# A change to a kernel

A Trainium2 kernel in raw Bass for eight cores. Each change is traced through the code before it is run; then its result is given, and at the end why.

## The inputs

From the reference program:

~~~python
D_MODEL = 1024
BATCH = 16
SEQ = 256
DEPTH = 1
DEC_BATCH = 8
DEC_SEQ = 1024
GRID_W = 64
CHUNK = 64
EPS = 1e-6
N_MOD = 9
D_FF = 2816
GLA_HEADS = 4
GLA_DK = 128
GLA_DV = 256
GLA_LOWRANK = 16
GLA_TAU = 16.0
GLA_QK = GLA_HEADS * GLA_DK
GLA_V = GLA_HEADS * GLA_DV
SSD_HEADS = 16
SSD_HEAD_DIM = 64
SSD_GROUPS = 2
SSD_STATE = 128
SSD_INNER = SSD_HEADS * SSD_HEAD_DIM
SSD_BC = SSD_GROUPS * SSD_STATE
SSD_CONV_DIM = SSD_INNER + 2 * SSD_BC
CONV_K = 3
D_MIX = GLA_V + SSD_INNER
IN_SIZES = (GLA_QK, GLA_QK, GLA_V, GLA_V, GLA_LOWRANK, GLA_LOWRANK,
            SSD_INNER, SSD_CONV_DIM, SSD_HEADS, SSD_HEADS)
N_IN = sum(IN_SIZES)
def setup_inputs(seed: int = 0) -> dict:
    key = jax.random.key(seed)
    ks = jax.random.split(key, 32)
    f32 = jnp.float32
    nrm = lambda k, shape, scale: jax.random.normal(k, shape, f32) * scale
    dt0 = jnp.exp(jax.random.uniform(ks[20], (DEPTH, 2, SSD_HEADS), f32,
                                     math.log(1e-3), math.log(1e-1)))
    return {
        'x_prompt': nrm(ks[0], (BATCH, SEQ, D_MODEL), 1.0),
        'x_sample': nrm(ks[1], (DEC_BATCH, DEC_SEQ, D_MODEL), 1.0),
        'state_gla': nrm(ks[2], (DEC_BATCH, DEPTH, 2, GLA_HEADS, GLA_DK, GLA_DV), 1.0),
        'state_ssd': nrm(ks[3], (DEC_BATCH, DEPTH, 2, SSD_HEADS, SSD_HEAD_DIM, SSD_STATE), 0.1),
        'c': nrm(ks[4], (DEC_BATCH, D_MODEL), 1.0),
        'c_ctx': nrm(ks[5], (D_MODEL,), 1.0),
        'norm_ffn1': 1.0 + nrm(ks[6], (DEPTH, D_MODEL), 0.02),
        'norm_mix': 1.0 + nrm(ks[7], (DEPTH, D_MODEL), 0.02),
        'norm_ffn2': 1.0 + nrm(ks[8], (DEPTH, D_MODEL), 0.02),
        'w_mod': nrm(ks[9], (DEPTH, D_MODEL, N_MOD * D_MODEL), 0.5 * D_MODEL ** -0.5),
        'b_mod': nrm(ks[10], (DEPTH, N_MOD * D_MODEL), 0.02),
        'ffn1_w_in': nrm(ks[11], (DEPTH, D_MODEL, 2 * D_FF), D_MODEL ** -0.5),
        'ffn1_w_out': nrm(ks[12], (DEPTH, D_FF, D_MODEL), D_FF ** -0.5),
        'ffn2_w_in': nrm(ks[13], (DEPTH, D_MODEL, 2 * D_FF), D_MODEL ** -0.5),
        'ffn2_w_out': nrm(ks[14], (DEPTH, D_FF, D_MODEL), D_FF ** -0.5),
        'w_in': nrm(ks[15], (DEPTH, D_MODEL, N_IN), D_MODEL ** -0.5),
        'gla_w_a2': nrm(ks[16], (DEPTH, 2, GLA_LOWRANK, GLA_QK), GLA_LOWRANK ** -0.5),
        'gla_b_a': nrm(ks[17], (DEPTH, 2, GLA_QK), 0.1),
        'gla_norm_w': 1.0 + nrm(ks[18], (DEPTH, GLA_DV), 0.02),
        'conv_w': nrm(ks[19], (DEPTH, CONV_K, CONV_K, SSD_CONV_DIM), 1.0 / CONV_K),
        'conv_b': nrm(ks[21], (DEPTH, SSD_CONV_DIM), 0.02),
        'dt_bias': dt0 + jnp.log(-jnp.expm1(-dt0)),
        'a_log': jnp.log(jax.random.uniform(ks[22], (DEPTH, 2, SSD_HEADS), f32, 1.0, 16.0)),
        'd_skip': 1.0 + nrm(ks[23], (DEPTH, SSD_HEADS), 0.1),
        'ssd_norm_w': 1.0 + nrm(ks[24], (DEPTH, SSD_INNER), 0.02),
        'w_out': nrm(ks[25], (DEPTH, D_MIX, D_MODEL), D_MIX ** -0.5),
        'final_norm': 1.0 + nrm(ks[26], (D_MODEL,), 0.02),
    }
~~~

## The kernel

This version passes the check below. Parts that the changes do not touch are left out, as marked.

~~~python
import contextlib
import numpy as np
import concourse.bass as bass
import concourse.mybir as mybir
from concourse.bass_utils import run_bass_kernel_spmd
F32 = mybir.dt.float32
BF16 = mybir.dt.bfloat16
AF = mybir.ActivationFunctionType
ALU = mybir.AluOpType
D = 1024
TOK = 1536
NCH = 12
# ... lines 13 to 18 left out
class Signals:
# ... lines 20 to 30 left out
    def inc(self, name, *key):
        return self._up(1, name, key)
    def dma(self, name, *key):
        return self._up(16, name, key)
    def at(self, name, *key):
        value = self.table[(name,) + key] if self.table else 1
        return self._sem(name), value
# ... lines 38 to 45 left out
    def take(self, b, kind, *key):
        before = self.last.get(b)
        self.last[b] = (kind,) + key
        self.noted[(kind,) + key] = b
        if before is None:
            return []
        name = self.freed[before[0]]
        sem, value = self.sig.at(name, *before[1:])
        if self.known.get(name, 0) >= value:
            return []
        self.known[name] = value
        return [(sem, value)]
    def ap(self, b):
        return self.ps[:, b * 512:(b + 1) * 512]
    def of(self, kind, *key):
        return self.ap(self.table[(kind,) + key] if self.table else 0)
# ... lines 62 to 64 left out
    def take(self, nelem, dt, align=512):
        self.off = (self.off + align - 1) // align * align
        o = self.base + self.off
        self.off += nelem * _esize(dt)
        assert self.off <= self.size, (self.off, self.size)
        return view(self.sb, o, nelem, dt)
# ... lines 71 to 92 left out
def program(table):
    nc = bass.Bass("TRN2", target_bir_lowering=False)
    def din(name, shape):
        return nc.dram_tensor(name, list(shape), F32, kind="ExternalInput").ap()
    def dout(name, shape):
        return nc.dram_tensor(name, list(shape), F32, kind="ExternalOutput").ap()
# ... lines 99 to 122 left out
    with contextlib.ExitStack() as es:
        sb = es.enter_context(nc.sbuf_tensor("SB", [128, SB_BYTES // 4], F32))
        ps = es.enter_context(nc.psum_tensor("PS", [128, 4096], F32))
        sig = Signals(nc, es, table.get("signals", {}))
        at, inc, dma = sig.at, sig.inc, sig.dma
        banks = Banks(ps, sig, table.get("banks", {}), {
            "rt": "cols", "mod": "modT", "x0": "xT0", "x1": "xT1", "ss": "rs_ln", "g": "sgt", "u": "actT", "o": "xres",
            "row": "bcT", "af": "afT", "dtp": "dt_raw", "q": "qT", "k": "kT", "kt": "kit", "vr": "rs",
            "gate": "gate_e", "d1": "Ek", "cF": "cF", "cB": "comb", "kv": "Sg", "po": "og",
            "ot": "oT", "xc": "pad", "cv": "xc", "xt0": "xtok0", "xt1": "xtok1", "bt": "btok", "cum": "cumS", "cb": "CB",
            "sin": "Sinit", "rec": "Srec", "sout": "stg", "bb": "eL", "yin": "yadd", "byf": "t1", "byb": "t2",
# ... lines 134 to 139 left out
        identF = cst[:, 0:128]
# ... lines 141 to 162 left out
        ARENA = SB_BYTES - arena0
# ... lines 164 to 174 left out
            def take(self, key, until):
                i = self.turn % NSLOT
                self.turn += 1
                before, self.until[i] = self.until[i], until
                self.noted[key] = i
                return i, ([at(*before)] if before else [])
            def of(self, key, k, ncol):
                i = self.past[key] if self.past else 0
                return view(sb, slot_off[i], k * ncol, BF16).rearrange("p (k c) -> p k c", k=k)
# ... lines 184 to 186 left out
        MA = Room(sb, arena0, ARENA)
        MM = Room(sb, o_mm, 20480)
# ... lines 189 to 194 left out
        dsk_bc = bcT[:, 1280:1296]
# ... lines 196 to 204 left out
        class Mix:
            def __init__(self, w, T0, NT, seqs, v, is2d):
# ... lines 207 to 263 left out
                self.padv = MA.take(6 * self.PADN, BF16).rearrange("p (j t) -> p j t", j=6)
                MM.off = 0
                self.Ss = [[MM.take(512, F32) for _ in range(2)] for _ in seqs]
                self.SM = MM.take(2 * 4 * NCK * 8, F32).rearrange("p (d k c h) -> p d k c h", d=2, k=4, c=NCK)
                MM_ph = MM.off
                self.diag = [[MM.take(128, BF16, 256) for _ in range(9)] for _ in range(2)]
                MA.off = MA_scan
# ... lines 271 to 284 stand in the diff
                self.rsd = MM.take(NCK, F32, 256)
                self.T_yn = [MM.take(512, BF16) for _ in range(2)]
                self.units = [(c, d, half) for c in range(NCK) for d in range(2) for half in range(2)]
            def tok(self, tl):
                return slice(self.T0 + tl * 512, self.T0 + (tl + 1) * 512)
            def chunk(self, c):
                return slice(self.T0 + c * 128, self.T0 + (c + 1) * 128)
# ... lines 292 to 307 left out
            def scan_chunk(self, si, d, i):
                cs = self.seqs[si][0]
# ... lines 310 to 314 left out
            def first(self, d, c):
                return any(init == "zero" and c == (cs[0] if d == 0 else cs[-1]) for cs, init, _ in self.seqs)
            def steps(self, i):
# ... lines 318 to 328 stand in the diff
        bc3 = lambda a: a.unsqueeze(2).to_broadcast([128, 8, 64])
        f128 = lambda a: a.rearrange("p (c f) -> p c f", f=128)
        f256 = lambda a: a.rearrange("p (c f) -> p c f", f=256)
        f8 = lambda a: a.rearrange("p (c h) -> p c h", h=8)
# ... lines 333 to 335 left out
        def pe_prog(e):
            def begin(kind, *key, bank=None):
                b = banks.next() if bank is None else bank
                for w in banks.take(b, kind, *key):
                    e.wait_ge(*w)
                return banks.ap(b)
# ... lines 342 to 492 left out
            def ssd(M, g):
# ... lines 494 to 522 left out
                BT, CT = M.xcBC[:, 0, :], M.xcBC[:, 1, :]
                n8 = NCK * 8
                for d in range(2):
                    cl = slice(d * 16 + 8 * g, d * 16 + 8 * g + 8)
                    bk = begin("cum", w, g, d)
                    if g == 0 and d == 0:
                        e.wait_ge(*at("dtal", w))
# ... lines 530 to 532 left out
                for c4 in range(NCK // 4):
                    bk = begin("cb", w, g, c4)
                    for cc in range(4):
                        o = slice((c4 * 4 + cc) * 128, (c4 * 4 + cc + 1) * 128)
                        ins = e.matmul(bk[:, cc * 128:(cc + 1) * 128], BT[:, o], CT[:, o], start=True, stop=True)
                    ins.then_inc(*inc("f_cb", w, g, c4))
                for si, (cs, init, oidx) in enumerate(M.seqs):
                    for d in range(2):
                        if init == "load":
# ... lines 542 to 553 stand in the diff
                    bb = begin("bb", w, g, u, bank=M.units.index(u) % 2)
                    e.matmul(bb.rearrange("p (h t) -> p h t", h=4), identB, negm[d], start=True, stop=False)
                    for h4 in range(4):
                        o_ = bb[:, h4 * 128:(h4 + 1) * 128]
                        e.matmul(o_, M.dtah[:, c, c0 + h4:c0 + h4 + 1].to_broadcast([128, 128]), TRIb[d],
                                 start=False, stop=False)
# ... lines 560 to 608 stand in the diff
                    for g in range(2):
                        bt = begin("yt%d" % g, w, c).bitcast(BF16)
# ... lines 611 to 620 left out
            e.transpose(bk[:, 128:248], rtB[0:120, :], identF[0:120, 0:120]).then_inc(*inc("f_rt"))
# ... lines 622 to 663 left out
        def act_prog(e):
# ... lines 665 to 675 left out
            def norm_mod(i):
                for t in range(3):
# ... lines 678 to 680 left out
                    for k in range(8):
                        e.wait_ge(*at("tm", i, t, k))
                        e.activation(hT[:, k, t * 512:(t + 1) * 512], tmp[(t * 8 + k) % 3], AF.Identity,
                                     bias=modT[:, 3 * i * 8 + k, grp(t):grp(t) + 1],
                                     scale=sclT[:, i, k, grp(t):grp(t) + 1]).then_inc(*inc("hT", i, t, k))
# ... lines 686 to 696 left out
            def gla(M, h):
# ... lines 698 to 729 left out
                for i in range(M.nstep):
                    for si, d, c, on in M.steps(i):
                        if M.first(d, c):
                            continue
                        if i == 0:
                            e.wait_ge(*at("wst", w, h, d))
                            e.wait_ge(*at("sg_ld%d" % d, w, h))
                            scale = M.egref(d, c)
                        else:
                            e.wait_ge(*at("Sg", w, h, si, d, i - 1))
                            scale = M.wst[:, d, c:c + 1]
# ... lines 741 to 757 left out
            def ssd(M, g):
# ... lines 759 to 765 left out
                for j in range(6):
                    ci = M.conv_channel(g, j)
                    for tl in range(NTL):
                        e.wait_ge(*at("f_cv", w, g, j, tl))
                        e.activation(M.xc(j)[:, tl * 512:(tl + 1) * 512], banks.of("cv", w, g, j, tl), AF.Silu,
                                     bias=colsB[:, 108 + ci:109 + ci]).then_inc(*inc("xc", w, g, j, tl))
                for c in range(1, NCK, 2):
                    e.wait_ge(*at("f_xt1", w, g, c))
                    e.copy(M.x_tok[:, c, :], banks.of("xt1", w, g, c).bitcast(BF16)[:, 0:512]) \
                        .then_inc(*inc("xtok1", w, g, c))
                n8 = NCK * 8
                for d in range(2):
                    bk = banks.of("cum", w, g, d)
                    e.wait_ge(*at("ncum", w, g, d))
                    e.activation(M.SM[:, d, 1], f8(bk[:, 0:n8]), AF.Exp)
                    e.activation(M.SM[:, d, 2], f8(bk[:, n8:2 * n8]), AF.Exp).then_inc(*inc("wend", w, g, d))
                    e.activation(M.SM[:, d, 3], f8(bk[:, 2 * n8:3 * n8]), AF.Exp).then_inc(*inc("cumS", w, g, d))
# ... lines 783 to 821 stand in the diff
                e.wait_ge(*at("f_x1", c))
                e.copy(xT[:, 4:8, c * 128:(c + 1) * 128],
# ... lines 824 to 828 left out
            e.activation(a_bc, a_bc, AF.Exp).then_inc(*inc("aexp"))
            for M in MIX:
                w = M.w
                e.wait_ge(*at("dt_raw", w))
# ... lines 833 to 838 stand in the diff
                    ssd(M, g)
                e.wait_ge(*at("sst", w))
                e.activation(M.sst, M.sst, AF.Ln, bias=EPS, scale=1.0 / 1024).then_inc(*inc("sln", w))
                e.wait_ge(*at("sln", w))
                e.activation(M.rsd, M.sst, AF.Exp, scale=-0.5).then_inc(*inc("rsd", w))
# ... lines 844 to 864 left out
        def dve_prog(e):
# ... lines 866 to 912 left out
            def gla(M, h):
                w, NCK, NTL = M.w, M.NCK, M.NTL
                def split(d, c4):
                    cs, lf = slice(c4 * 4, c4 * 4 + 4), M.T_l[(d * (NCK // 4) + c4) % 2]
# ... lines 917 to 928 left out
                for d in range(2):
                    for c4 in range(NCK // 4):
                        n = d * (NCK // 4) + c4
                        Eq, Ek, cs = M.T_Eq[n % 2], M.T_Ek[n % 2], slice(c4 * 4, c4 * 4 + 4)
# ... lines 933 to 948 left out
                for c4 in range(NCK // 4):
                    cs = slice(c4 * 4, c4 * 4 + 4)
# ... lines 951 to 961 left out
                for i in range(M.nstep):
                    for si, d, c, on in M.steps(i):
                        if not on:
                            continue
                        S, kv = M.Sg[si][d], banks.of("kv", w, h, si, d, i)[:, 0:256]
# ... lines 967 to 969 left out
                        else:
                            scale = M.egref(d, c) if i == 0 else M.wst[:, d, c:c + 1]
# ... lines 972 to 987 left out
            def ssd(M, g):
# ... lines 989 to 1007 left out
                for c4 in range(NCK // 4):
                    e.wait_ge(*at("f_bt", w, g, c4))
                    e.tensor_copy(M.B_tok[:, c4 * 4:c4 * 4 + 4, :],
                                  f128(banks.of("bt", w, g, c4).bitcast(BF16)[:, 0:512])).then_inc(*inc("btok", w, g, c4))
                n8 = NCK * 8
# ... lines 1013 to 1020 stand in the diff
                    for d in range(2):
                        if init == "zero":
                            e.memset(M.Ss[si][d], 0.0).then_inc(*inc("Szero", w, g, si, d))
# ... lines 1024 to 1098 stand in the diff
                e.tensor_tensor(M.sst, M.ssacc[:, 0:NCK], M.ssacc[:, NCK:2 * NCK], ALU.add).then_inc(*inc("sst", w))
                e.wait_ge(*at("rsd", w))
                for c in range(NCK):
                    for g in range(2):
                        if c > 0:
                            e.wait_ge(*at("f_yt%d" % g, w, c - 1))
                        e.scalar_tensor_tensor(M.T_yn[g], M.yz[g][:, c, :], M.rsd[:, c:c + 1],
                                               snw_bc[:, g * 512:(g + 1) * 512], ALU.mult, ALU.mult).then_inc(*inc("yn", w, c, g))
# ... lines 1107 to 1131 left out
            for n, (lo, hi) in enumerate(((0, 512), (512, 1024), (1024, 1360))):
                e.wait_ge(*at("f_row", n))
                e.tensor_copy(bcT[:, lo:hi], banks.of("row", n)[:, 0:hi - lo]).then_inc(*inc("bcT", n))
            e.wait_ge(*at("aexp"))
            e.tensor_scalar(a_bc, a_bc, -1.0, None, ALU.mult).then_inc(*inc("a_bc"))
            for d in range(2):
                e.tensor_scalar(negm[d], TRI[d].unsqueeze(1).to_broadcast([128, 4, 128]), -1.0, 30000.0, ALU.add, ALU.mult)
            for M in MIX:
                w, NCK = M.w, M.NCK
                for d in range(2):
                    for tl in range(M.NTL):
                        e.wait_ge(*at("f_af", w, d, tl))
                        e.tensor_copy(M.afT[d][0:16, tl * 512:(tl + 1) * 512], banks.of("af", w, d, tl)[0:16, :]) \
                            .then_inc(*inc("afT", w, d, tl))
                c32 = lambda a: a.unsqueeze(1).to_broadcast([128, NCK, 32])
                e.wait_ge(*at("f_dtp", w))
                e.tensor_tensor(M.dt, banks.of("dtp", w)[:, 0:NCK * 32].rearrange("p (c h) -> p c h", h=32), c32(dtb_bc),
                                ALU.add).then_inc(*inc("dt_raw", w))
                e.wait_ge(*at("dt", w))
                e.tensor_tensor(M.dta, M.dt, c32(a_bc), ALU.mult).then_inc(*inc("dta", w))
                e.wait_ge(*at("dta", w))
# ... lines 1153 to 1158 stand in the diff
                    ssd(M, g)
                ssd_out(M)
            norm_scale(2)
# ... lines 1162 to 1168 left out
        def pool_prog(e):
            def load(key, k, pieces, until):
# ... lines 1171 to 1176 left out
                for p in pieces:
                    n = p.shape[1]
                    e.dma_start(out=sv[:, :, o:o + n], in_=p.rearrange("(k p) c -> p k c", p=128)) \
                        .then_inc(*dma("slot%d" % i, key))
# ... lines 1181 to 1183 left out
            def ffn(i):
# ... lines 1185 to 1188 left out
                    if mod_after_in(i, b):
                        mod(mod_after_in(i, b))
                for m in range(8):
# ... lines 1192 to 1197 stand in the diff
                    load(("wo", M.w, part, blk), nk, [w_out[row0:row0 + nk * 128, blk * ncol:(blk + 1) * ncol]],
                         ("f_o", 1, M.w, part, (blk + 1) * (ncol // 128) - 1, M.NTL - 1))
            def gate_weight(M, h):
# ... lines 1201 to 1208 left out
            for M in MIX:
# ... lines 1210 to 1224 left out
                        wout(M, h, h * 256, 2)
                for g in range(2):
                    load(("X", w, g), 8, [w_in[:, 4128 + g * 512:4128 + (g + 1) * 512]], ("f_xc", w, g, 3, NTL - 1))
# ... lines 1228 to 1234 stand in the diff
            e.dma_start(out=rtA[0:120, :], in_=rt[0:120, :]).then_inc(*dma("consts", 1))
            e.dma_start(out=rtB[0:120, :], in_=rt[120:240, :]).then_inc(*dma("consts", 2))
            for c in range(NCH):
# ... lines 1238 to 1240 left out
                e.dma_start(out=stage[c % 2], in_=xin[c * 128:(c + 1) * 128, :]).then_inc(*dma("x%d" % (c % 2), c))
            e.wait_ge(*at("hT", 1, 2, 7))
            for n, (lo, src) in enumerate(((0, gnw), (256, snw), (1280, dsk), (1296, dtb), (1328, alog))):
                e.dma_start(out=rowtab[0:1, lo:lo + src.shape[1]], in_=src).then_inc(*dma("rows", n))
            for M in MIX:
                w = M.w
                for h in range(4):
                    for si, (cs, init, oidx) in enumerate(M.seqs):
                        for d in range(2):
                            if init == "load":
                                e.wait_ge(*at("comb", w, h, M.NCK // 4 - 1))
                                e.dma_start(out=M.Sg[si][d], in_=sg_in[d, h]).then_inc(*dma("sg_ld%d" % d, w, h))
                    for si, (cs, init, oidx) in enumerate(M.seqs):
                        for d in range(2):
                            if oidx is not None:
                                e.wait_ge(*at("Sfin", w, h, si, d))
                                e.dma_start(out=nsg_out[oidx, d, h], in_=M.Sg[si][d]).then_inc(*dma("nsg", w, h, si, d))
                for g in range(2):
# ... lines 1259 to 1267 stand in the diff
                        for d in range(2):
                            if oidx is not None:
# ... lines 1270 to 1276 stand in the diff
                e.dma_start(out=y_out[c * 128:(c + 1) * 128, :], in_=stage[c % 2]).then_inc(*dma("y%d" % (c % 2), c))
            e.wait_ge(*at("nsg", 0, 3, 1, 1))
            e.wait_ge(*at("nss", 0, 1, 1, 1, 3))
# ... lines 1280 to 1288 left out
def build():
    _, table = program({})
    nc, _ = program(table)
# ... lines 1292 to 1331 left out
def kernel(**inputs):
# ... lines 1333 to 1341 left out
    nss = np.zeros((16, 1, 2, 16, 64, 128), np.float32)
# ... lines 1343 to 1350 left out
~~~

## The check

Each version is built for the chip and then run in the instruction-level simulator with its race detector on. The run must end, and the outputs must be finite and agree with the reference within bounds. A version can fail by a data race, a semaphore race, a deadlock, NaN or inf, wrong values, a read of memory that it has not written, or a refusal by the build. The simulator fills memory that was never written with NaN and refuses most reads of bytes that still belong to an earlier tile. The race detector takes semaphore waits and drains, with what follows from them, as order. Queue order serves between TensorE's matmuls and transposes, except in the row-tile case below; on another engine it does not order a compute instruction's write after an earlier compute instruction's read, whatever the distance. It also counts as data races, when nothing orders them, two engines on one PSUM bank and 32-partition quadrant, reads included; two matmuls from different row tiles of one tiling mode into one bank and quadrant; and two Pool instructions in which different Q7 cores both read or both write the same 16 partitions, the cores being counted from each operand's start partition. A wait on an engine's compute instruction covers its earlier compute instructions. Most reads of SBUF or PSUM bytes last written under another tensor's name are refused, padding included.

## Change 1, to the kernel above

~~~diff
--- before.py
+++ after.py
@@ -271,14 +271,17 @@
                 self.Sstore = [c3(512) for _ in range(2)]
                 self.CB = c3(128, F32)
                 self.T_t1 = [MA.take(512, F32) for _ in range(2)]
-                self.T_t2 = MA.take(512, F32)
-                self.T_zs = MA.take(512, F32)
+                self.T_t2 = [MA.take(512, F32) for _ in range(2)]
                 self.T_junk = MA.take(512, F32)
                 MM.off = MM_ph
-                MM.take(1024, F32)
-                self.T_eL = [MM.take(128, F32) for _ in range(4)]
-                self.T_scr = [MM.take(128, BF16) for _ in range(4)]
-                self.T_xw = [MM.take(512, BF16) for _ in range(2)]
+                self.T_eL = [MM.take(512, F32).rearrange("p (h t) -> p h t", h=4) for _ in range(2)]
+                self.T_scr = [MM.take(512, BF16).rearrange("p (h t) -> p h t", h=4) for _ in range(2)]
+                self.T_xw = [[MM.take(512, BF16) for _ in range(2)] for _ in seqs]
+                spare = MM if is2d else MA
+                self.T_xd = spare.take(512, F32)
+                self.T_zs = [spare.take(512, F32) for _ in range(2)]
+                self.T_stg = [[] if is2d else [MA.take(512, F32) for _ in range(2)] for _ in seqs]
+                self.T_sin = [self.T_junk, self.T_t1[0]]
                 MA.off, MM.off = MA_ssd, 0
                 self.yT = MA.take(8 * NT, BF16).rearrange("p (j t) -> p j t", j=8)
                 self.sst = MM.take(NCK, F32, 256)
@@ -318,11 +321,10 @@
                 for si, (cs, init, oidx) in enumerate(self.seqs):
                     for d in range(2):
                         yield si, d, self.scan_chunk(si, d, i), init == "zero" or i < len(cs) - 1
-            def deferred(self, ui):
-                if ui < max(self.nstep - 1, 7) or ui % 4 != 3:
-                    return []
-                first = 0 if ui - 4 < max(self.nstep - 1, 7) else ui // 4
-                return list(range(first, ui // 4 + 1))
+            def out_slot(self, c):
+                return max(4 * c + 3, self.nstep - 1 + 2 * c)
+            def at_slot(self, ui, after):
+                return [c for c in range(self.NCK) if self.out_slot(c) + after == ui]
         MIX = [Mix(0, 0, 512, [([0, 1], "zero", 0), ([2, 3], "zero", 1)], 0, False),
                Mix(1, 512, 1024, [(list(range(8)), "load", None)], 1, True)]
         v3 = lambda a: a.rearrange("p (h q) -> p h q", h=8)
@@ -542,12 +544,12 @@
                             e.wait_ge(*at("ss_ld%d" % d, w, g))
                             bk = begin("sin", w, g, si, d)
                             for q in range(4):
-                                ins = e.transpose(bk[:, q * 128:(q + 1) * 128], M.T_junk[:, q * 128:(q + 1) * 128], identF)
+                                ins = e.transpose(bk[:, q * 128:(q + 1) * 128], M.T_sin[d][:, q * 128:(q + 1) * 128], identF)
                             ins.then_inc(*inc("f_sin", w, g, si, d))
                 misc = [0]
                 def next_misc():
                     misc[0] += 1
-                    return 2 + (misc[0] - 1) % 2
+                    return (2, 3, 7)[misc[0] % 3]
                 def st_A(u):
                     c, d, half = u
                     c0 = d * 16 + 8 * g + 4 * half
@@ -560,49 +562,57 @@
                         ins = e.matmul(o_, M.dtal[:, c, c0 + h4:c0 + h4 + 1].to_broadcast([128, 128]), TRIb[d],
                                        start=False, stop=(h4 == 3))
                     ins.then_inc(*inc("f_bb", w, g, u))
-                def st_C(c):
-                    gc = slice(c * 128, (c + 1) * 128)
-                    for d, kind in ((0, "byf"), (1, "byb")):
-                        e.wait_ge(*at("Sst", w, g, d, c))
-                        e.matmul(begin(kind, w, g, c, bank=next_misc()), CT[:, gc], M.Sstore[d][:, c, :],
-                                 start=True, stop=True).then_inc(*inc("f_" + kind, w, g, c))
+                def gate_z(c):
                     if c == 0:
                         e.wait_ge(*slots.landed(("Z", w, g)))
                     sZ = slots.of(("Z", w, g), 8, 512)
                     bz = begin("bz", w, g, c, bank=next_misc())
                     acc(bz, [(hT[:, k, M.chunk(c)], sZ[:, k, :]) for k in range(8)]).then_inc(*inc("f_bz", w, g, c))
+                def from_states(c):
+                    gc = slice(c * 128, (c + 1) * 128)
+                    for d, kind in ((1, "byb"), (0, "byf")):
+                        e.wait_ge(*at("Sst", w, g, d, c))
+                        e.matmul(begin(kind, w, g, c, bank=next_misc()), CT[:, gc], M.Sstore[d][:, c, :],
+                                 start=True, stop=True).then_inc(*inc("f_" + kind, w, g, c))
+                def recur(i):
+                    for si, d, c, on in M.steps(i):
+                        if on:
+                            e.wait_ge(*at("xw", w, g, si, d, i))
+                            e.matmul(begin("rec", w, g, si, d, i, bank=next_misc()), M.B_tok[:, c, :], M.T_xw[si][d],
+                                     start=True, stop=True).then_inc(*inc("f_rec", w, g, si, d, i))
+                def states_out():
+                    for si, (cs, init, oidx) in enumerate(M.seqs):
+                        for d in range(2):
+                            if oidx is not None:
+                                e.wait_ge(*at("Srec", w, g, si, d, M.nstep - 1))
+                                bk = begin("sout", w, g, si, d, bank=next_misc())
+                                for q in range(4):
+                                    ins = e.transpose(bk[:, q * 128:(q + 1) * 128], M.Ss[si][d][:, q * 128:(q + 1) * 128],
+                                                      identF)
+                                ins.then_inc(*inc("f_sout", w, g, si, d))
                 st_A(M.units[0])
+                st_A(M.units[1])
                 for ui, u in enumerate(M.units):
                     c, d, half = u
-                    if ui + 1 < len(M.units):
-                        st_A(M.units[ui + 1])
-                    if half == 0:
-                        yin = begin("yin", w, g, c, d, bank=4 + 2 * (c % 2) + d)
+                    if ui < M.nstep:
+                        recur(ui)
+                    if ui + 2 < len(M.units):
+                        st_A(M.units[ui + 2])
+                    for c_ in M.at_slot(ui, 0):
+                        gate_z(c_)
+                    if ui == 5:
+                        states_out()
+                    if ui % 4 == 0:
+                        yin = begin("yin", w, g, c, bank=4 + c % 3)
+                    e.wait_ge(*at("scr", w, g, u))
                     for h4 in range(4):
                         hh = half * 4 + h4
-                        e.wait_ge(*at("scr", w, g, u, h4))
-                        ins = e.matmul(yin[:, hh * 64:(hh + 1) * 64], M.T_scr[h4], M.x_tok[:, c, hh * 64:(hh + 1) * 64],
-                                       start=True, stop=True)
-                        ins.then_inc(*inc("f_scr", w, g, u, h4))
-                    if ui < M.nstep:
-                        for si, d_, c_, on in M.steps(ui):
-                            if on:
-                                e.wait_ge(*at("xw", w, g, si, d_, ui))
-                                e.matmul(begin("rec", w, g, si, d_, ui, bank=next_misc()), M.B_tok[:, c_, :],
-                                         M.T_xw[d_], start=True, stop=True) \
-                                    .then_inc(*inc("f_rec", w, g, si, d_, ui))
-                    if ui == M.nstep - 1:
-                        for si, (cs, init, oidx) in enumerate(M.seqs):
-                            for d_ in range(2):
-                                if oidx is not None:
-                                    e.wait_ge(*at("Srec", w, g, si, d_, M.nstep - 1))
-                                    bk = begin("sout", w, g, si, d_, bank=next_misc())
-                                    for q in range(4):
-                                        ins = e.transpose(bk[:, q * 128:(q + 1) * 128],
-                                                          M.Ss[si][d_][:, q * 128:(q + 1) * 128], identF)
-                                    ins.then_inc(*inc("f_sout", w, g, si, d_))
-                    for c_ in M.deferred(ui):
-                        st_C(c_)
+                        ins = e.matmul(yin[:, hh * 64:(hh + 1) * 64], M.T_scr[ui % 2][:, h4, :],
+                                       M.x_tok[:, c, hh * 64:(hh + 1) * 64],
+                                       start=(d == 0 and hh == 0), stop=(d == 1 and hh == 7))
+                    ins.then_inc(*inc("f_scr", w, g, u))
+                    for c_ in M.at_slot(ui, 0):
+                        from_states(c_)
             def ssd_out(M):
                 w = M.w
                 for c in range(M.NCK):
@@ -783,39 +793,40 @@
                 for c4 in range(NCK // 4):
                     e.wait_ge(*at("f_cb", w, g, c4))
                     e.copy(M.CB[:, c4 * 4:c4 * 4 + 4, :], f128(banks.of("cb", w, g, c4))).then_inc(*inc("CB", w, g, c4))
-                def st_C(c):
-                    e.wait_ge(*at("f_bz", w, g, c))
-                    if c > 0:
-                        e.wait_ge(*at("yz", w, g, c - 1))
-                    e.activation(M.T_zs, banks.of("bz", w, g, c), AF.Tanh, scale=0.5).then_inc(*inc("tz", w, g, c))
-                    e.wait_ge(*at("yz", w, g, c))
-                    o = g * NCK + c
-                    if c == 0 and M.seqs[0][2] is not None:
-                        e.wait_ge(*at("nss", w, g, len(M.seqs) - 1, 1, 3))
-                    e.activation(M.T_junk, M.yz[g][:, c, :], AF.Square, accum_out=M.ssacc[:, o:o + 1]) \
-                        .then_inc(*inc("ssq", w, g, c))
-                for ui, u in enumerate(M.units):
+                def exps(ui, u):
                     c, d, half = u
+                    e.wait_ge(*at("f_bb", w, g, u))
+                    if ui >= 2:
+                        e.wait_ge(*at("scr", w, g, M.units[ui - 2]))
                     for h4 in range(4):
                         hh = half * 4 + h4
-                        if h4 == 0:
-                            e.wait_ge(*at("f_bb", w, g, u))
-                        if ui > 0:
-                            e.wait_ge(*at("scr", w, g, M.units[ui - 1], h4))
-                        ins = e.activation(M.T_eL[h4], banks.of("bb", w, g, u)[:, h4 * 128:(h4 + 1) * 128], AF.Exp,
-                                           bias=M.SM[:, d, 0, c, hh:hh + 1])
-                        ins.then_inc(*(inc("eL", w, g, u) if h4 == 3 else inc("eLh", w, g, u, h4)))
+                        ins = e.activation(M.T_eL[ui % 2][:, h4, :], banks.of("bb", w, g, u)[:, h4 * 128:(h4 + 1) * 128],
+                                           AF.Exp, bias=M.SM[:, d, 0, c, hh:hh + 1])
+                    ins.then_inc(*inc("eL", w, g, u))
+                def store_states(i):
+                    for si, d, c, on in M.steps(i):
+                        if i > 0:
+                            e.wait_ge(*at("Srec", w, g, si, d, i - 1))
+                        elif M.seqs[si][1] == "zero":
+                            e.wait_ge(*at("Szero", w, g, si, d))
+                        else:
+                            e.wait_ge(*at("Sinit", w, g, si, d))
+                        e.copy(M.Sstore[d][:, c, :], M.Ss[si][d]).then_inc(*inc("Sst", w, g, d, c))
+                for ui in range(len(M.units) + 4):
+                    if ui < len(M.units):
+                        exps(ui, M.units[ui])
                     if ui < M.nstep:
-                        for si, d_, c_, on in M.steps(ui):
-                            if ui > 0:
-                                e.wait_ge(*at("Srec", w, g, si, d_, ui - 1))
-                            elif M.seqs[si][1] == "zero":
-                                e.wait_ge(*at("Szero", w, g, si, d_))
-                            else:
-                                e.wait_ge(*at("Sinit", w, g, si, d_))
-                            e.copy(M.Sstore[d_][:, c_, :], M.Ss[si][d_]).then_inc(*inc("Sst", w, g, d_, c_))
-                    for c_ in M.deferred(ui):
-                        st_C(c_)
+                        store_states(ui)
+                    for c in M.at_slot(ui, 1):
+                        e.wait_ge(*at("f_bz", w, g, c))
+                        if c >= 2:
+                            e.wait_ge(*at("yz", w, g, c - 2))
+                        e.activation(M.T_zs[c % 2], banks.of("bz", w, g, c), AF.Tanh, scale=0.5).then_inc(*inc("tz", w, g, c))
+                    for c in M.at_slot(ui, 4):
+                        e.wait_ge(*at("yz", w, g, c))
+                        o = g * NCK + c
+                        e.activation(M.T_junk, M.yz[g][:, c, :], AF.Square, accum_out=M.ssacc[:, o:o + 1]) \
+                            .then_inc(*inc("ssq", w, g, c))
             e.wait_ge(*at("cols"))
             e.activation(scT, cols[:, 72:88], AF.Silu).then_inc(*inc("scT"))
             for c in range(NCH):
@@ -833,6 +844,8 @@
                 e.activation(M.dt, M.dt, AF.Exp).then_inc(*inc("dt_e", w))
                 e.wait_ge(*at("dt_e", w))
                 e.activation(M.dt, M.dt, AF.Ln, bias=1.0).then_inc(*inc("dt", w))
+                e.wait_ge(*at("dtmax", w))
+                e.activation(M.dta, M.dta, AF.Ln).then_inc(*inc("lndt", w))
                 for h in range(4):
                     gla(M, h)
                 for g in range(2):
@@ -1013,8 +1026,9 @@
                 for d in range(2):
                     cl = slice(d * 16 + 8 * g, d * 16 + 8 * g + 8)
                     e.wait_ge(*at("f_cum", w, g, d))
-                    e.tensor_scalar(M.SM[:, d, 0], f8(banks.of("cum", w, g, d)[:, 0:n8]), -1.0, None, ALU.mult) \
-                        .then_inc(*inc("ncum", w, g, d))
+                    e.wait_ge(*at("lndt", w))
+                    e.scalar_tensor_tensor(M.SM[:, d, 0], f8(banks.of("cum", w, g, d)[:, 0:n8]), -1.0, M.dta[:, :, cl],
+                                           ALU.mult, ALU.add).then_inc(*inc("ncum", w, g, d))
                     e.wait_ge(*at("wend", w, g, d))
                     e.tensor_tensor(M.SM[:, d, 2], M.SM[:, d, 2], M.dt[:, :, cl], ALU.mult).then_inc(*inc("wdt", w, g, d))
                 for si, (cs, init, oidx) in enumerate(M.seqs):
@@ -1024,75 +1038,74 @@
                         else:
                             e.wait_ge(*at("f_sin", w, g, si, d))
                             e.tensor_copy(M.Ss[si][d], banks.of("sin", w, g, si, d)).then_inc(*inc("Sinit", w, g, si, d))
-                def st_C(c):
-                    t1, t2 = M.T_t1[c % 2], M.T_t2
+                def weighted_x(i):
+                    for si, d, c, on in M.steps(i):
+                        if on:
+                            if i > 0:
+                                e.wait_ge(*at("f_rec", w, g, si, d, i - 1))
+                            e.tensor_tensor(v3(M.T_xw[si][d]), v3(M.x_tok[:, c, :]), bc3(M.SM[:, d, 2, c, :]), ALU.mult) \
+                                .then_inc(*inc("xw", w, g, si, d, i))
+                def recur(i):
+                    for si, d, c, on in M.steps(i):
+                        if on:
+                            S = M.Ss[si][d]
+                            e.wait_ge(*at("Sdec", w, g, si, d, i))
+                            e.wait_ge(*at("f_rec", w, g, si, d, i))
+                            e.tensor_tensor(S, S, banks.of("rec", w, g, si, d, i), ALU.add) \
+                                .then_inc(*inc("Srec", w, g, si, d, i))
+                def states_out():
+                    for si, (cs, init, oidx) in enumerate(M.seqs):
+                        for d in range(2):
+                            if oidx is not None:
+                                e.wait_ge(*at("f_sout", w, g, si, d))
+                                if g > 0:
+                                    e.wait_ge(*at("nss", w, g - 1, len(M.seqs) - 1, 1, 3))
+                                e.tensor_copy(M.T_stg[si][d], banks.of("sout", w, g, si, d)).then_inc(*inc("stg", w, g, si, d))
+                def combine(c):
+                    t1, t2 = M.T_t1[c % 2], M.T_t2[c % 2]
+                    e.wait_ge(*at("f_byb", w, g, c))
+                    e.tensor_tensor(v3(t2), v3(banks.of("byb", w, g, c)), bc3(M.SM[:, 1, 1, c, :]), ALU.mult) \
+                        .then_inc(*inc("t2", w, g, c))
                     e.wait_ge(*at("f_byf", w, g, c))
                     e.tensor_tensor(v3(t1), v3(banks.of("byf", w, g, c)), bc3(M.SM[:, 0, 1, c, :]), ALU.mult) \
                         .then_inc(*inc("t1", w, g, c))
-                    e.wait_ge(*at("f_byb", w, g, c))
-                    if c > 0:
-                        e.wait_ge(*at("tsum", w, g, c - 1, 4))
-                    e.tensor_tensor(v3(t2), v3(banks.of("byb", w, g, c)), bc3(M.SM[:, 1, 1, c, :]), ALU.mult) \
-                        .then_inc(*inc("t2", w, g, c))
-                    e.wait_ge(*at("t2", w, g, c))
-                    e.tensor_tensor(t1, t1, t2, ALU.add).then_inc(*inc("tsum", w, g, c, 0))
-                    e.wait_ge(*at("tsum", w, g, c, 0))
-                    e.tensor_tensor(v3(t2), v3(M.x_tok[:, c, :]), bc3(dsk_bc[:, 8 * g:8 * g + 8]), ALU.mult) \
-                        .then_inc(*inc("tsum", w, g, c, 1))
-                    e.wait_ge(*at("f_scr", w, g, (c, 1, 1), 3))
-                    e.tensor_tensor(t1, t1, banks.of("yin", w, g, c, 0), ALU.add).then_inc(*inc("yadd", w, g, c, 0))
-                    e.wait_ge(*at("yadd", w, g, c, 0))
-                    e.tensor_tensor(t1, t1, banks.of("yin", w, g, c, 1), ALU.add).then_inc(*inc("yadd", w, g, c, 1))
-                    e.wait_ge(*at("yadd", w, g, c, 1))
-                    e.tensor_tensor(t1, t1, t2, ALU.add).then_inc(*inc("tsum", w, g, c, 4))
+                    e.wait_ge(*at("t1", w, g, c))
+                    e.wait_ge(*at("f_scr", w, g, (c, 1, 1)))
+                    e.tensor_tensor(t1, t1, banks.of("yin", w, g, c), ALU.add).then_inc(*inc("yadd", w, g, c))
+                def gated(c):
+                    t1, t2, zs = M.T_t1[c % 2], M.T_t2[c % 2], M.T_zs[c % 2]
                     e.wait_ge(*at("tz", w, g, c))
-                    e.scalar_tensor_tensor(M.T_zs, M.T_zs, 1.0, banks.of("bz", w, g, c), ALU.add, ALU.mult) \
-                        .then_inc(*inc("zs", w, g, c))
-                    e.wait_ge(*at("zs", w, g, c))
-                    e.scalar_tensor_tensor(M.yz[g][:, c, :], M.T_zs, 0.5, t1, ALU.mult, ALU.mult) \
-                        .then_inc(*inc("yz", w, g, c))
-                for ui, u in enumerate(M.units):
-                    c, d, half = u
-                    c0 = d * 16 + 8 * g
-                    if ui % 16 == 0:
-                        e.wait_ge(*at("CB", w, g, c // 4))
-                    for h4 in range(4):
-                        hh = half * 4 + h4
-                        e.wait_ge(*(at("eL", w, g, u) if h4 == 3 else at("eLh", w, g, u, h4)))
-                        if ui > 0:
-                            e.wait_ge(*at("f_scr", w, g, M.units[ui - 1], h4))
-                        e.scalar_tensor_tensor(M.T_scr[h4], M.T_eL[h4], M.dt[:, c, c0 + hh:c0 + hh + 1], M.CB[:, c, :],
-                                               ALU.mult, ALU.mult).then_inc(*inc("scr", w, g, u, h4))
+                    e.scalar_tensor_tensor(zs, zs, 1.0, banks.of("bz", w, g, c), ALU.add, ALU.mult).then_inc(*inc("zs", w, g, c))
+                    e.wait_ge(*at("yadd", w, g, c))
+                    e.wait_ge(*at("t2xd", w, g, c))
+                    e.tensor_tensor(t1, t1, t2, ALU.add).then_inc(*inc("tsum", w, g, c))
+                    e.wait_ge(*at("tsum", w, g, c))
+                    e.scalar_tensor_tensor(M.yz[g][:, c, :], zs, 0.5, t1, ALU.mult, ALU.mult).then_inc(*inc("yz", w, g, c))
+                e.wait_ge(*at("wdt", w, g, 1))
+                e.wait_ge(*at("cumS", w, g, 1))
+                e.wait_ge(*at("xtok1", w, g, NCK - 1))
+                weighted_x(0)
+                for ui in range(len(M.units) + 4):
+                    if ui < len(M.units):
+                        u = M.units[ui]
+                        c, d, half = u
+                        if ui % 16 == 0:
+                            e.wait_ge(*at("CB", w, g, c // 4))
+                        e.wait_ge(*at("eL", w, g, u))
+                        if ui >= 2:
+                            e.wait_ge(*at("f_scr", w, g, M.units[ui - 2]))
+                        e.tensor_tensor(M.T_scr[ui % 2], M.T_eL[ui % 2], M.CB[:, c, :].unsqueeze(1).to_broadcast([128, 4, 128]),
+                                        ALU.mult).then_inc(*inc("scr", w, g, u))
+                    if ui + 1 < M.nstep:
+                        weighted_x(ui + 1)
                     if ui < M.nstep:
-                        for si, d_, c_, on in M.steps(ui):
-                            if not on:
-                                continue
-                            S = M.Ss[si][d_]
-                            if ui == 0 and si == 0 and d_ == 0:
-                                e.wait_ge(*at("cumS", w, g, 1))
-                                e.wait_ge(*at("xtok1", w, g, NCK - 1))
-                            if ui + si > 0:
-                                e.wait_ge(*at("f_rec", w, g, *((si - 1, d_, ui) if si else (len(M.seqs) - 1, d_, ui - 1))))
-                            e.tensor_tensor(v3(M.T_xw[d_]), v3(M.x_tok[:, c_, :]), bc3(M.SM[:, d_, 2, c_, :]), ALU.mult) \
-                                .then_inc(*inc("xw", w, g, si, d_, ui))
-                            e.wait_ge(*at("Sst", w, g, d_, c_))
-                            e.tensor_tensor(v3(S), v3(S), bc3(M.SM[:, d_, 3, c_, :]), ALU.mult) \
-                                .then_inc(*inc("Sdec", w, g, si, d_, ui))
-                            e.wait_ge(*at("Sdec", w, g, si, d_, ui))
-                            e.wait_ge(*at("f_rec", w, g, si, d_, ui))
-                            e.tensor_tensor(S, S, banks.of("rec", w, g, si, d_, ui), ALU.add) \
-                                .then_inc(*inc("Srec", w, g, si, d_, ui))
-                    if ui == M.nstep - 1:
-                        for si, (cs, init, oidx) in enumerate(M.seqs):
-                            for d_ in range(2):
-                                if oidx is not None:
-                                    e.wait_ge(*at("f_sout", w, g, si, d_))
-                                    if si + d_ > 0:
-                                        e.wait_ge(*at("nss", w, g, *((si, 0) if d_ else (si - 1, 1)), 3))
-                                    e.tensor_copy(f128(M.T_junk), f128(banks.of("sout", w, g, si, d_))) \
-                                        .then_inc(*inc("stg", w, g, si, d_))
-                    for c_ in M.deferred(ui):
-                        st_C(c_)
+                        recur(ui)
+                    if ui == 6:
+                        states_out()
+                    for c in M.at_slot(ui, 1):
+                        combine(c)
+                    for c in M.at_slot(ui, 2):
+                        gated(c)
             def ssd_out(M):
                 w, NCK = M.w, M.NCK
                 e.wait_ge(*at("ssq", w, 1, NCK - 1))
@@ -1153,6 +1166,8 @@
                 e.tensor_copy(M.dtah, M.dta).then_inc(*inc("dtah", w))
                 e.wait_ge(*at("dtah", w))
                 e.tensor_tensor(M.dtal, M.dta, M.dtah, ALU.subtract).then_inc(*inc("dtal", w))
+                e.wait_ge(*at("dtal", w))
+                e.tensor_scalar(M.dta, M.dt, 1e-19, None, ALU.max).then_inc(*inc("dtmax", w))
                 for h in range(4):
                     gla(M, h)
                 for g in range(2):
@@ -1192,6 +1207,29 @@
                     load(("out", i, m), 22, [wo[:, m * 128:(m + 1) * 128]], ("f_o", i, m, 2))
                     if mod_after_out(i, m):
                         mod(mod_after_out(i, m))
+            def ssd(M, g):
+                w, NCK = M.w, M.NCK
+                e.wait_ge(*at("wdt", w, g, 1))
+                e.wait_ge(*at("cumS", w, g, 1))
+                e.wait_ge(*at("xtok1", w, g, NCK - 1))
+                for ui in range(len(M.units) + 4):
+                    if ui < M.nstep:
+                        for si, d, c, on in M.steps(ui):
+                            if on:
+                                S = M.Ss[si][d]
+                                e.wait_ge(*at("Sst", w, g, d, c))
+                                e.tensor_tensor(v3(S), v3(S), bc3(M.SM[:, d, 3, c, :]), ALU.mult) \
+                                    .then_inc(*inc("Sdec", w, g, si, d, ui))
+                    for c in M.at_slot(ui, 0):
+                        if c > 0:
+                            e.wait_ge(*at("t2xd", w, g, c - 1))
+                        e.tensor_tensor(v3(M.T_xd), v3(M.x_tok[:, c, :]), bc3(dsk_bc[:, 8 * g:8 * g + 8]), ALU.mult) \
+                            .then_inc(*inc("xd", w, g, c))
+                    for c in M.at_slot(ui, 1):
+                        t2 = M.T_t2[c % 2]
+                        e.wait_ge(*at("xd", w, g, c))
+                        e.wait_ge(*at("t2", w, g, c))
+                        e.tensor_tensor(t2, t2, M.T_xd, ALU.add).then_inc(*inc("t2xd", w, g, c))
             def wout(M, part, row0, nk):
                 ncol = 512 if nk > 2 else 1024
                 for blk in range(1024 // ncol):
@@ -1228,7 +1266,9 @@
                     load(("BC", w, g), 8, [w_in[:, 5152 + g * 128:5152 + (g + 1) * 128],
                                            w_in[:, 5408 + g * 128:5408 + (g + 1) * 128]], ("f_xc", w, g, 5, NTL - 1))
                     load(("Z", w, g), 8, [w_in[:, 3104 + g * 512:3104 + (g + 1) * 512]], ("f_bz", w, g, NCK - 1))
+                ssd(M, 0)
                 wout(M, 4, 1024, 8)
+                ssd(M, 1)
             ffn(2)
         def sp_prog(e):
             e.dma_start(out=cst, in_=consts_d).then_inc(*dma("consts", 0))
@@ -1259,9 +1299,9 @@
                     for si, (cs, init, oidx) in enumerate(M.seqs):
                         for d in range(2):
                             if init == "load":
-                                e.wait_ge(*(at("f_cb", w, g, M.NCK // 4 - 1) if d == 0 else at("f_sin", w, g, si, 0)))
+                                e.wait_ge(*at("f_cb", w, g, M.NCK // 4 - 1))
                                 for q in range(4):
-                                    e.dma_start(out=M.T_junk[:, q * 128:(q + 1) * 128],
+                                    e.dma_start(out=M.T_sin[d][:, q * 128:(q + 1) * 128],
                                                 in_=ss_in[d, 8 * g + 2 * q:8 * g + 2 * q + 2].rearrange("h p n -> (h p) n")) \
                                         .then_inc(*dma("ss_ld%d" % d, w, g))
                     for si, (cs, init, oidx) in enumerate(M.seqs):
@@ -1270,7 +1310,7 @@
                                 e.wait_ge(*at("stg", w, g, si, d))
                                 for q in range(4):
                                     e.dma_start(out=nss_out[oidx, d, 8 * g + 2 * q:8 * g + 2 * q + 2].rearrange("h p n -> (h p) n"),
-                                                in_=M.T_junk[:, q * 128:(q + 1) * 128]).then_inc(*dma("nss", w, g, si, d, q))
+                                                in_=M.T_stg[si][d][:, q * 128:(q + 1) * 128]).then_inc(*dma("nss", w, g, si, d, q))
             for c in range(NCH):
                 e.wait_ge(*at("yst0", c))
                 e.wait_ge(*at("yst1", c))
~~~

### Trace

**Step 1, the hunks.**
- Buffers: `T_t2` is doubled. `T_eL` and `T_scr` become two tiles of four heads, `T_xw` is per `[si][d]`, `T_xd`, `T_zs` and `T_stg` are new or moved, and `T_sin` aliases `T_junk` and `T_t1[0]`.
- `deferred` becomes `out_slot`/`at_slot`.
- PE: `T_sin[d]`; `next_misc` over banks 2, 3, 7; `gate_z`, `from_states`, `recur`, `states_out`; one `yin` bank per chunk at 4 + c%3, accumulating both directions.
- ACT: one `eL` signal per unit, `store_states`, delayed Tanh and Square; `lndt` is added.
- DVE: log dt is folded into `SM[:, d, 0]`; `weighted_x`, `recur`, `states_out`, `combine`, `gated`; `dtmax` is added.
- Pool: new `ssd(M, g)` doing `Sdec`, `xd`, `t2xd`, placed around `wout(M, 4, ...)`.
- SP: initial states go to `T_sin[d]`, final states leave from `T_stg`.

**Step 2, space in `MM` (20480 bytes).** Mix 0 (NCK 4, two sequences): `Ss` 8192, `SM` 1024, total 9216. Then `T_eL` 4096 gives 13312, `T_scr` 2048 gives 15360, `T_xw` 4096 gives 19456. Mix 1 (NCK 8): `Ss` 4096, `SM` 2048, total 6144; `T_eL` gives 10240, `T_scr` 12288, `T_xw` 14336, `T_xd` 16384, `T_zs` 20480. The assert is `self.off <= self.size`, so exactly 20480 is accepted. Mix 0 puts about 14 KiB more into `MA`, whose total cannot be formed; its token-sized tiles are half those of mix 1.

**Step 3, the log of dt.** `dtmax` overwrites `M.dta` after `wait_ge(*at("dtal", w))`, so both DVE readers have finished. ACT waits `dtmax`, and DVE waits `lndt` before reading `M.dta[:, :, cl]`. The new `scalar_tensor_tensor` has one PSUM input and one SBUF input, which is legal. exp(bb − cum + ln dt) carries the dt factor that the old `scr` multiplied in. The PE lines that feed "cum" are left out, but `st_A` reads `dtah` and `dtal`, not `dta`.

**Step 4, can one `yin` bank hold both directions?** `start=(d == 0 and hh == 0)` clears the bank's bits once. Heads 1 to 7 of d = 0 then find clear bits and overwrite, and d = 1 adds. The Trainium skill's PSUM page gives exactly this use of `first_mm`. Unit order is c, d, half, so no second `start` falls within a chunk. The bank is freed by `yadd` with key (w, g, c), which matches.

**Step 5, Pool operands.** Pool reads `Ss`, `SM`, `x_tok`, `dsk_bc`, `T_t2` and `T_xd`, all in SBUF and all starting at partition 0, so GpSimd's PSUM ban is not touched. It waits `wdt`, `cumS` and `xtok1` first. `Sdec` waits `Sst` for the copy out of S, and `Sst` at step i follows `Srec` at i−1.

**Step 6, the recurrence on mix 0: does the bank rotation agree with the new DVE order?** Mix 0 has sequences [0, 1] and [2, 3], both "zero", so `steps(0)` yields four entries: (0,0), (0,1), (1,0), (1,1), all with `on` true.

PE at ui = 0 runs `recur(0)`. Each matmul takes a bank through `return (2, 3, 7)[misc[0] % 3]`, with the counter at 1, 2, 3, 4:
- (0,0) takes bank 3.
- (0,1) takes bank 7.
- (1,0) takes bank 2.
- (1,1) takes bank 3 again.

On the fourth, `begin` calls `banks.take(3, "rec", ...)`, and `before` is ("rec", w, g, 0, 0, 0). The map says "rec" is freed by "Srec", so PE must wait for `Srec(w, g, 0, 0, 0)`. For w = 0, g = 0 nothing has put "Srec" into `known` yet, so the wait is emitted. `f_rec(w, g, 1, 1, 0)` comes only from the matmul behind that wait.

**Step 7, who produces `Srec(0,0,0)`, and when?** Only DVE's `recur(0)` does. The DVE loop at ui = 0 runs, in this order:
- the `scr` multiply;
- `if ui + 1 < M.nstep: weighted_x(ui + 1)`;
- `if ui < M.nstep: recur(ui)`.

The line that defines `nstep` is left out, but two-chunk sequences scanned by `for i in range(M.nstep)`, with `states_out` taking `nstep - 1` as the final step, make it 2. So `weighted_x(1)` runs first. For each of the four entries it does `e.wait_ge(*at("f_rec", w, g, si, d, i - 1))`, ending with `f_rec(w, g, 1, 1, 0)`.

DVE therefore waits for PE's fourth matmul before it reaches `recur(0)`, while PE's fourth matmul waits for the first addition inside `recur(0)`. Each wait stands ahead of the other's producer in an in-order stream, and no other engine increments either name.

**Step 8, can any schedule avoid it?** Four consecutive `next_misc` calls over three banks always bring the fourth back to the first one's bank, whatever the counter's start, and nothing between the four entries changes the counter. The earlier code gave each `Srec` right after its own `xw` and `f_rec` inside one iteration, so two banks were enough there. Engine speeds play no part, because explicit semaphore waits close the cycle.

**Step 9, do the engines get as far as ui = 0?** PE issues `st_A` for units 0 and 1 first, in banks 0 and 1. `weighted_x(0)` waits for nothing in the loop. The DVE `scr` multiply at ui = 0 needs `CB` and `eL(units[0])`, and ACT's first `exps` needs only `f_bb`. So both sides reach their waits. Pool's `Sdec(0)` can finish, and that releases nothing in the cycle.

**Step 10, remaining places, briefly.** Mix 1 has one sequence, so two `rec` matmuls per step fit three banks; from the second step on, bank reuse needs only `Srec` of an earlier step. Pool issues the g = 1 loads before `ssd(M, 0)`; `NSLOT` is left out, so a second stall through the "Z" slot can be neither shown nor excluded. `T_t1[0]` as the d = 1 load target is filled after the last `f_cb`; for g = 1 the PE lines before that are left out, so its order against the g = 0 tail is not settled. `T_stg` reuse at g = 1 waits `nss` of g = 0.

**Step 11, weighing.** The cycle of steps 6 and 7 is met in mix 0, g = 0, at the first recurrence step, before any of mix 1's open points, and it is certain on every schedule. The arena sum and the slot count remain open but have nothing printed against them. The forecast is a hang: PE on `Srec`, DVE on `f_rec`.

Verdict before the run: it deadlocks (chance of passing: 3 in 100).

### Result

The version deadlocked.

~~~text
DeadlockException: Deadlock detected!
simulate(): machine quiescent with 5 timeline(s) still parked — deadlock:
  Core 0: PE waits for DVE, DVE waits for PE.
  Core 0: PE is stuck at I-3625 (EventSemaphore, just before kernel.py:581): s_Srec (Sem177) is 0 and must be >= 1. DVE I-13892 (TensorTensor, kernel.py:1054) would add 1, but comes 4 instructions after I-13888, where DVE is stuck; 43 more instructions would add to it.
  Core 0: DVE is stuck at I-13888 (EventSemaphore, just before kernel.py:1046): s_f_rec (Sem176) is 3 and must be >= 4. PE I-3626 (Matmult, kernel.py:581) would add 1, but comes 1 instruction after I-3625, where PE is stuck; 40 more instructions would add to it.
  Core 0: PL is stuck at I-16339 (EventSemaphore, just before kernel.py:1221): s_Sst (Sem183) is 4 and must be >= 5. ACT I-11057 (TensorCopy, kernel.py:814) would add 1, but comes 1 instruction after I-11056, where ACT is stuck; 43 more instructions would add to it.
  Core 0: ACT is stuck at I-11056 (EventSemaphore, just before kernel.py:814): s_Srec (Sem177) is 0 and must be >= 1. DVE I-13892 (TensorTensor, kernel.py:1054) would add 1, but comes 4 instructions after I-13888, where DVE is stuck; 43 more instructions would add to it.
  Core 0: SP is stuck at I-16744 (EventSemaphore, just before kernel.py:1312): s_stg (Sem190) is 0 and must be >= 1. DVE I-13946 (TensorCopy, kernel.py:1063) would add 1, but comes 58 instructions after I-13888, where DVE is stuck; 7 more instructions would add to it.
~~~

## Trying a fix

Steps 6 and 7: PE I-3625 lacks `s_Srec` >= 1, DVE I-13888 has `s_f_rec` 3 of 4. `recur(ui)` must precede `weighted_x(ui + 1)`; a fourth bank would cure only this count. The change also dropped ACT's `nss` wait, leaving `T_stg`'s reads unordered against likely arena reuse.

~~~diff
--- before.py
+++ after.py
@@ -825,4 +825,6 @@
                     for c in M.at_slot(ui, 4):
                         e.wait_ge(*at("yz", w, g, c))
+                        if c == NCK - 1 and M.seqs[0][2] is not None:
+                            e.wait_ge(*at("nss", w, g, len(M.seqs) - 1, 1, 3))
                         o = g * NCK + c
                         e.activation(M.T_junk, M.yz[g][:, c, :], AF.Square, accum_out=M.ssacc[:, o:o + 1]) \
@@ -1097,8 +1099,8 @@
                         e.tensor_tensor(M.T_scr[ui % 2], M.T_eL[ui % 2], M.CB[:, c, :].unsqueeze(1).to_broadcast([128, 4, 128]),
                                         ALU.mult).then_inc(*inc("scr", w, g, u))
+                    if ui < M.nstep:
+                        recur(ui)
                     if ui + 1 < M.nstep:
                         weighted_x(ui + 1)
-                    if ui < M.nstep:
-                        recur(ui)
                     if ui == 6:
                         states_out()
~~~

DVE's first addition needs only `Sdec` and the first `f_rec`, so it frees bank 3 for PE's fourth matmul; `xw` of step 1 still comes before PE's `recur(1)`. The `nss` wait stands before the last Square, long after `states_out`, so it closes no cycle. No space changes. The main risk is an arena overlap or an ordering in left-out lines, such as a `pad` writer, that the hang hid. Chance of passing: 77 in 100.

The patched version failed with a data race.

~~~text
RaceCondition: Single-core race (core 0)
WRITE(SB) without proper synchronization with prior op WRITE(SB) which is Activation instruction #873, but this WRITE is only synchronized with Activation instructions through #872.
Prior Instruction I-12041 : ACT Activation out=[dt.float32@SB_set+52096:[[52736, 128], [1, 512]], dt.float32@SB_set+41216:[[52736, 128], [1, 1]]] in=[dt.bfloat16@SB_set+74240:[[105472, 128], [1, 512]], 0, 1, 0] func=ActivationFunctionType.Square  update:S[s_ssq]++1
Current Instruction I-12058 : ACT Activation out=[dt.float32@SB_set+52096:[[52736, 128], [1, 512]], dt.float32@SB_set+41217:[[52736, 128], [1, 1]]] in=[dt.bfloat16@SB_set+74752:[[105472, 128], [1, 512]], 0, 1, 0] func=ActivationFunctionType.Square  update:S[s_ssq]++1
~~~

### A second try, on top of the first

The deadlock is gone; its repair held, but the patch left another fault that the hang hid. ACT's `Square` I-12058 writes the same `T_junk` (52096) as I-12041, ACT #873, but is ordered only through #872. The second outputs, 41216 and 41217, are neighbouring `ssacc` columns. In mix 1 `out_slot` gives 7, 9, 11, 15, so the Squares of chunks 0 and 1 stand at 11 and 13. `yz` of chunk 1 is made in DVE's slot 11, and `scr` of unit 11 also reaches only ACT's `eL` of slot 11, issued before chunk 0's Square. Chunk 2 at 15 repeats this. The change's delayed `at_slot(ui, 4)` loop set it off. A repair must wait for the previous `ssq`, which serves every spacing.

~~~diff
--- before.py
+++ after.py
@@ -827,4 +827,6 @@
                         if c == NCK - 1 and M.seqs[0][2] is not None:
                             e.wait_ge(*at("nss", w, g, len(M.seqs) - 1, 1, 3))
+                        if c > 0:
+                            e.wait_ge(*at("ssq", w, g, c - 1))
                         o = g * NCK + c
                         e.activation(M.T_junk, M.yz[g][:, c, :], AF.Square, accum_out=M.ssacc[:, o:o + 1]) \
~~~

Each Square now waits for the completion of the one before, so consecutive writes of `T_junk` are ordered in both mixes. The awaited increment comes from an earlier ACT instruction, so no cycle or new count arises. `T_t1`, `T_t2` and `T_zs` recount as ordered at slots 7, 9, 11 and 15. What remains is an overlap between arena tiles and left-out writers in mix 1 or the output phase. Chance of passing: 80 in 100.

The patched version passed the check.

The run confirms both orders together in the simulator (not run on a chip). The `ssq` wait removes the reported race, but no printed line reads `T_junk` between these Squares and each Square has its own `ssacc` column, so by the printed code this wait satisfies the check and protects no value. "A repair must wait for the previous `ssq`": two alternating targets could serve too. "`recur(ui)` must precede `weighted_x(ui + 1)`" is too strict as well: taking the entries one by one, each addition before that entry's next `xw`, would also break the cycle. "Each Square now waits": chunk 0's does not. The swap costs mix 1 its early `weighted_x`. The `nss` wait guessed at left-out lines and is unproven alone.

## Why change 1 failed

A wait may stand ahead of a release only if what it waits for does not need that release. Four "rec" entries per step in mix 0 need more than three banks, so DVE has to release the first bank before it asks for the last product. Before the change, each entry's `Srec` followed its own `xw` and `f_rec` within one iteration, which kept even two banks safe.

The second fault has its own rule, from the check: two ACT writes to the same bytes of one buffer need an order between them, by a drain or by a wait that covers the earlier one, directly or through other engines. A wait that reaches only an older ACT instruction does not give it. Where the delayed slots lie close together, `yz` of the next chunk can be finished without any wait on the previous Square.

By the code, the first fault is explicit semaphore waits on two in-order streams, so a chip running the same program would stop as well (not run).

The trace in hindsight. The forecast before the change was right: step 6 with step 7 decided it. Step 7 inferred `nstep` = 2 because its defining line is left out. Step 10 is too broad where it says that from the second step on bank reuse in mix 1 needs only `Srec`: the first "rec" matmul of that step is the third `next_misc` call and takes bank 2, which no "rec" matmul of that pass has used, so its last user is of an earlier phase. The verdict does not rest on this. Step 10 left `NSLOT` and the `T_t1[0]` load open; the patched version, which leaves both as they were, settles them for the simulator. Step 2's unsummed `MA` is settled too: the build succeeded. The trace did not examine the repeated `T_junk` writes by Square; the run after the first try showed that race, and the `ssq` wait, the only edit between the two runs, removed it. Nor did it examine the dropped ACT wait on "nss"; the patched version restores one before the last Square of mix 0's groups, and no run shows whether it was needed.

To carry over. When a loop is split so that one engine does all of step i+1's preparation before step i's releases, count the buffers or banks the partner takes within one step for each shape: if it needs more than the rotation holds, the release it waits for sits behind the wait for its own output. When work is delayed by slots, recheck for each spacing which wait orders one write of a shared buffer after the last.
